# A change to a kernel

A Trainium2 kernel in raw Bass. Each change is traced through the code before it is run; then its result is given, and at the end why.

## The inputs

From the reference program:

~~~python
D_MODEL = 1024
BATCH = 1
SEQ = 512
DEPTH = 1
N_META = 16
GRID_W = 64
Q_BLOCK = 128
ROPE_THETA = 10000.0
MLA_HEADS = 4
Q_LORA = 256
KV_LORA = 128
NOPE_DIM = 128
ROPE_DIM = 64
V_DIM = 128
QK_DIM = NOPE_DIM + ROPE_DIM
GQA_HEADS = 4
GQA_KV_HEADS = 2
GQA_DIM = 128
AXIAL_HALF = GQA_DIM // 2
MLA_WIDTH = MLA_HEADS * V_DIM
GQA_WIDTH = GQA_HEADS * GQA_DIM
MIX_WIDTH = MLA_WIDTH + GQA_WIDTH
IN_SPLITS = (Q_LORA, KV_LORA, ROPE_DIM, GQA_HEADS * GQA_DIM, GQA_KV_HEADS * GQA_DIM, GQA_KV_HEADS * GQA_DIM)
IN_COLS = sum(IN_SPLITS)
IN_OFFSETS = tuple(int(o) for o in np.cumsum(IN_SPLITS)[:-1])
N_EXPERTS = 32
TOP_K = 4
D_FF = D_MODEL
SWIGLU_LIMIT = 7.0
SWIGLU_ALPHA = 1.702
RMS_EPS = 1e-6
LN_EPS = 1e-5
DEEPNORM_ALPHA = (2.0 * DEPTH) ** 0.25
DEEPNORM_BETA = (8.0 * DEPTH) ** -0.25
CHUNK = 64
N_PREV_CHUNKS = 8
BAND = (N_PREV_CHUNKS + 1) * CHUNK
HEAD_DIM = 64
H_A = 8
H_B = 4
V_DIM_B = 2 * HEAD_DIM
W_A = H_A * HEAD_DIM
QK_B = H_B * 2 * HEAD_DIM
REL_CLIP = 128
def setup_inputs(seed=0):
    out = dict(first_inputs(seed))
    for name, value in second_inputs(seed + 1).items():
        if name != "x":
            out[name + "_2"] = value
    return out
def setup_inputs(seed=0):
    import zlib
    import numpy as np
    out = dict(_drawn_inputs(seed))
    spreads = {}
    factors = {'b_router': 3.862,
     'b_gate_up': 8.0,
     'b_down': 5.836,
     'b_gate_2': 6.491,
     'rel_bias_2': 3.876,
     'lambda_q1_2': 8.0,
     'lambda_k1_2': 8.0,
     'lambda_q2_2': 64.0,
     'lambda_k2_2': 51.616,
     'subln_g_2': 5.459,
     'ln1_b_2': 2.712,
     'ln2_b_2': 2.797}
    for name, (base, spread) in spreads.items():
        noise = np.random.default_rng([zlib.crc32(name.encode()), seed]).standard_normal(out[name].shape)
        drawn = base * np.exp(spread * noise) if base else spread * noise
        out[name] = __import__('jax').numpy.asarray(drawn.astype(out[name].dtype))
    for name, factor in factors.items():
        out[name] = (out[name] * factor).astype(out[name].dtype)
    return out
~~~

## The kernel

This version passes the check below. Parts that the changes do not touch are left out, as marked.

~~~python
import math
from contextlib import ExitStack
import concourse.bass as bass
from concourse import mybir
F32 = mybir.dt.float32
I32 = mybir.dt.int32
U32 = mybir.dt.uint32
F32R = mybir.dt.float32r
ALU = mybir.AluOpType
ACT = mybir.ActivationFunctionType
AX = mybir.AxisListType
P = 128
D = 1024
KD = D // P
S = 512
NT = S // P
META = 16
L = S + META
LH = L // 2
QLORA, KVLORA, ROPE, NOPE, VDIM = 256, 128, 64, 128, 128
HM = 4
HG, HKV = 4, 2
# ... lines 23 to 25 left out
E, TOPK = 32, 4
T = 128
EMBED_ORDER = (4, 0, 1, 2, 3)
XTRA = (S * TOPK - E) // T
ITEMS = E + XTRA
# ... lines 31 to 37 stand in the diff
SW = 4096
NW, NH = 3, 2
PIECES = 4
SPLIT_A = ((4, 0), (5, 6), (6, 11))
SPLIT_B = ((7, 0), (8, 8))
# ... lines 43 to 45 left out
DH = 64
# ... lines 47 to 52 left out
CHAINS = {
    "turned_psum": [("hT_psum", 9), ("oT_psum", 8), ("h1T_psum", 8), ("x2T_psum", 8), ("o2T_psum", 8),
# ... lines 55 to 67 left out
    "copied_act": [("z_raw", 14), ("vg_raw", 5), ("qr_raw", 4), ("qn_out", 4), ("v_out", 5), ("va2_out", 4),
                   ("qa2_out", 4), ("ka2_out", 4), ("qb2_out", 4), ("kb2_out", 4), ("vb2_out", 4)],
# ... lines 70 to 74 left out
    "ln_out": [("ln0_out", 5)] + [(f"ln{n}_out", 4) for n in (1, 2, 3)] + [("ln4_out", 8)],
    "ln_gb": [(f"ln{n}_gb", 32) for n in range(5)],
    "misc_act": [("sines", 2), ("gate_exp", 4), ("lam_exp", 1), ("gT_out", 1)],
    "partner_dve": [("rope_sin", 14), ("rope2_sin", 8)],
# ... lines 79 to 87 left out
    "rope_pool": [("rope_done", 14), ("rope2_done", 8)],
}
for _t in range(4):
    CHAINS[f"tile{_t}_moved"] = [(f"x{_t}_in", 16), (f"h1_{_t}_out", 16),
                                 (f"x2_{_t}_out", 16), (f"x2_{_t}_back", 16)]
# ... lines 93 to 101 left out
def build(nc, A, out):
    ctx = ExitStack()
    with ctx:
# ... lines 105 to 115 left out
        PS = ctx.enter_context(nc.psum_tensor("PS", [P, 8, 512], F32))
        ring_at = -(-nc.sbuf_base // 32) * 32
        ring = sb("ring", [P, 2 * CS * BW])
# ... lines 119 to 136 left out
        ident, permG, permB, triu, ones = (cm[:, i, :] for i in range(5))
        EPS_LN, EPS_1, EPS_2, INV, SGN = (colc[:, i:i + 1] for i in range(5))
        TOKID1, PAD1, PMOD = colc[:, 6:10], colc[:, 10:11], colc[:, 11:12]
        def v(at, *shape, parts=P, of=act):
            n = 1
            for x in shape:
                n *= x
            a = of[0:parts, at:at + n]
            if len(shape) == 2:
                a = a.rearrange("p (a b) -> p a b", a=shape[0])
            if len(shape) == 3:
                a = a.rearrange("p (a b c) -> p a b c", a=shape[0], b=shape[1])
            return a
        def part(at, *shape, parts=P):
            return v(at, *shape, parts=parts, of=act_parts)
        HN = v(0, 5, D)
        HT = v(5120, KD, L)
        qnT = v(5120, HM, S)
        knT = v(7168, HM, L)
        qaT = v(9344, 2, S)
        kvaT = v(10368, L)
        kpe, kpe_all = v(10896, L, parts=ROPE), v(10896, L)
        qgT = v(11424, HG, S)
        kgT = v(13472, HKV, L)
        V = v(14528, 5, HM * VDIM)
        Vg = v(17088, 5, HKV * VDIM)
        qrT, qrT_all = v(18368, HM, S, parts=ROPE), v(18368, HM, S)
        Pb = v(20416, 2, L)
        PTb = v(21472, 2, 5 * P)
        sqb = v(20416, 2, 1024)
        cosM, sinM = v(22752, L, parts=ROPE), v(23280, L, parts=ROPE)
        cosG, sinG = v(23808, L), v(24336, L)
        rb = v(24864, 2, L)
# ... lines 170 to 175 stand in the diff
        wqb = ring[:, 20480:22016].rearrange("p (k c) -> p k c", k=2)
        wkvb = ring[:, 22016:23040]
        w_o_s = ring[:, 12288:20480].rearrange("p (k c) -> p k c", k=KD)
        w_o_lo = ring_parts[:, 12288:20480].rearrange("p (k c) -> p k c", k=KD)
        w_o_hi = [part(at, D) for at in (5120, 6144, 7168, 8192, 14528, 15552, 18368, 19392)]
        H1 = ring[:, 20480:24576].rearrange("p (t d) -> p t d", t=NT)
# ... lines 182 to 233 left out
        W1 = [ring[:, c * BW:(c + 1) * BW] for c in range(CH)]
        W1lo = [nc.alloc_sbuf_tensor_at(f"low{c}", [P, BW], F32R, offset=ring_at + 4 * BW * c)[:, :] for c in range(CH)]
        W1hi = [part(12288 + c * BW, BW) for c in range(CS)]
        XN = v(0, NT, D)
        qa2, ka2 = v(8192, 4, S), v(10240, 4, S)
        va2 = v(12288, NT, S)
        qb2, kb2 = v(14336, 4, S), v(16384, 4, S)
        vb2 = v(18432, NT, S)
        e1b = v(20480, 2, S)
        e2b = v(21504, 2, S)
        pt2 = v(22528, 2, S)
# ... lines 245 to 251 stand in the diff
        W2 = [ring[:, i * SW:(i + 1) * SW] for i in range(NW)]
        W2lo = [ring_parts[:, i * SW:(i + 1) * SW] for i in range(NW)]
        W2hi = [ring_parts[:, (NW + i) * SW:(NW + i + 1) * SW] for i in range(NH)]
        X2hi = part(4096, KD, S)
# ... lines 256 to 270 left out
        def slot_used(n):
            kind, c = plan_block2()[n]
            return {"in": (f"{('qa2', 'ka2', 'va2', 'qb2', 'kb2', 'vb2', 'gate0', 'gate0', 'gate1', 'gate1')[c % 10]}"
# ... lines 274 to 277 left out
        lamv = sb("lamv", [P, 4, DH])
# ... lines 279 to 289 left out
        def past(name, value):
            on, base = BASE.get(name, (name, 0))
            return sem[on], base + value
        def signal(name, by=1):
            given[name] = given.get(name, 0) + by
            return sem[BASE.get(name, (name, 0))[0]]
        def latest(name):
            return past(name, given[name])
        def put(name, b):
            on = signal(name)
            where[name, given[name]] = b
            return on
        def bank_of(name, n):
            return PS[:, where[name, n], :]
        @block.tensor
        def _(eng):
# ... lines 306 to 310 left out
            def mm(o, lhsT, rhs, first=True, last=True, **kw):
                return eng.matmul(o, lhsT, rhs, start=first, stop=last, **kw)
            def turn(src, name, freed, n=P, ident_n=P):
# ... lines 314 to 316 left out
                for j, s_ in enumerate(src):
                    ins = eng.transpose(PS[:, b, j * P:j * P + n], s_, ident[0:n, 0:n])
# ... lines 319 to 341 left out
            zb = [(ZQA, P, 0, S), (ZQA + P, P, 0, S), (ZKVA, P, 0, LH), (ZKVA, P, LH, L),
                  (ZKPE, ROPE, 0, LH), (ZKPE, ROPE, LH, L)]
            zb += [(ZQG + h * P, P, 0, S) for h in range(HG)]
            zb += [(ZKG + j * P, P, a, a + LH) for j in range(HKV) for a in (0, LH)]
            def z_block(n):
# ... lines 347 to 351 left out
                for k in range(KD):
                    ins = mm(PS[0:w, b, 0:b_ - a], w_in_s[:, k, c:c + w], HT[:, k, a:b_], k == 0, k == KD - 1)
                ins.then_inc(put("z_psum", b), 1)
            def sum_squares(j):
                eng.wait_ge(*past("squared", j + 1))
                w = S if j == 0 or 3 <= j < 7 else LH
# ... lines 358 to 360 left out
                for m in range(2 if j == 0 else 1):
                    ins = mm(PS[:, b, 0:w], ones, sqb[:, j % 2, m * S:m * S + w], m == 0, m == (j == 0))
                ins.then_inc(put("ss_psum", b), 1)
            def partner(n):
# ... lines 365 to 380 stand in the diff
                mm(PS[0:m.shape[0], b, 0:w], m, src).then_inc(put("rope_psum", b), 1)
            for n in range(7):
                z_block(n)
            for j in range(7):
# ... lines 385 to 387 left out
            for n in range(2):
                partner(n)
            for t in range(5):
# ... lines 391 to 394 left out
                for k in range(KD):
                    ins = mm(PS[0:n, b, 0:HKV * VDIM], HT[:, k, t * P:t * P + n], w_in_s[:, k, ZVG:ZCOLS],
# ... lines 397 to 401 left out
            eng.wait_ge(*past("normed", 1))
            for h in range(HM):
# ... lines 404 to 406 left out
                for k in range(2):
                    ins = mm(PS[0:ROPE, b, :], wqb[:, k, h * QK + NOPE:(h + 1) * QK], qaT[:, k, :], k == 0, k == 1)
                ins.then_inc(put("qr_psum", b), 1)
            for h in range(HM):
# ... lines 411 to 413 left out
                for k in range(2):
                    ins = mm(PS[:, b, :], wqb[:, k, h * QK:h * QK + NOPE], qaT[:, k, :], k == 0, k == 1)
                ins.then_inc(put("qn_psum", b), 1)
            for n in range(2, 6):
                partner(n)
            eng.wait_ge(*past("normed", 3))
            for h in range(HM):
                for a in range(2):
# ... lines 422 to 424 left out
                    ins = mm(PS[:, b, 0:LH], wkvb[:, h * 256:h * 256 + NOPE], kvaT[:, a * LH:(a + 1) * LH])
                    ins.then_inc(put("kn_psum", b), 1)
            wv = wkvb.rearrange("p (h c) -> p h c", h=HM)[:, :, NOPE:]
            for t in range(5):
# ... lines 429 to 432 left out
                mm(PS[0:n, b, :].rearrange("p (h c) -> p h c", h=HM), kvaT[:, t * P:t * P + n], wv).then_inc(
                    put("v_psum", b), 1)
            def scores(u):
# ... lines 436 to 442 left out
                for a in range(2):
# ... lines 444 to 446 left out
                    keys = slice(a * LH, (a + 1) * LH)
                    if h < HM:
                        mm(PS[:, b, 0:LH], qnT[:, h, t * P:(t + 1) * P], knT[:, h, keys], True, False)
                        ins = mm(PS[:, b, 0:LH], qrT_all[:, h, t * P:(t + 1) * P], kpe_all[:, keys], False, True)
                    else:
                        ins = mm(PS[:, b, 0:LH], qgT[:, h - HM, t * P:(t + 1) * P], kgT[:, (h - HM) // 2, keys])
                ins.then_inc(put("s_psum", b), 1)
            def turn_probs(u):
# ... lines 455 to 463 left out
                eng.transpose(PS[0:META, b1, 0:P], Pb[:, u % 2, 4 * P:L], ident).then_inc(put("pT_psum", b1), 1)
            def attend(u):
# ... lines 466 to 473 left out
                for j in range(5):
                    g = (h - HM) // 2
                    val = V[:, j, h * P:(h + 1) * P] if h < HM else Vg[:, j, g * P:(g + 1) * P]
                    ins = mm(PS[:, b, 0:P], PTb[:, u % 2, j * P:(j + 1) * P], val, j == 0, j == 4)
# ... lines 478 to 481 left out
                     ("oT_out", NT * g + t + 1))
            U = (HM + HG) * NT
            for u in range(U + 2):
                if u == HM * NT:
# ... lines 486 to 493 stand in the diff
                    attend(u - 2)
                if 18 <= u < 22:
                    turn_heads1(0, u - 18)
            def turn_tile(t):
# ... lines 498 to 501 left out
            def router(t):
# ... lines 503 to 508 left out
                for k in range(KD):
                    ins = mm(PS[:, b, 0:E], H1T[:, k, t * P:(t + 1) * P], wr[:, k, :], k == 0, k == KD - 1)
                ins.then_inc(put("logits_psum", b), 1)
            def project(g, t):
                eng.wait_ge(*past("oT_out", NT * g + t + 1))
                rows = slice(t * P, (t + 1) * P)
                for hf in range(2):
# ... lines 516 to 519 left out
                    for k in range(4 * g, 4 * g + 4):
                        if t == 0 and hf == 0:
                            eng.wait_ge(*past("wo_low", k + 1))
                        mm(PS[:, b, :], oThi[:, k, rows], w_o_hi[k][:, cols], k == 4 * g, False)
                        mm(PS[:, b, :], oThi[:, k, rows], w_o_lo[:, k, cols], False, False)
                        ins = mm(PS[:, b, :], oTlo[g][:, k - 4 * g, rows], w_o_hi[k][:, cols], False, k == 4 * g + 3)
# ... lines 526 to 541 left out
            def ranks(t):
                eng.wait_ge(*past("tile_routed", 3 * t + 3))
                for s_ in range(t + 1):
                    mm(PS[:, rank_bank, t * E:(t + 1) * E], triu if s_ == t else ones, Mm[:, s_, :], s_ == 0, s_ == t)
# ... lines 546 to 551 left out
            for t in range(NT):
                ins = mm(PS[0:E, rank_bank, 256:257], Mm[:, t, :], ones[:, 0:1], t == 0, t == NT - 1)
# ... lines 554 to 558 left out
            mm(PS[:, b, 0:E], xc.to_broadcast([E, P]), triu[0:E, 0:E])
            ins = mm(PS[0:E, b, 64:65], triu[0:E, 0:E], xc)
# ... lines 561 to 565 left out
            mm(PS[:, b, 0:17], ones[0:E, :], Fm[:, 0:17]).then_inc(put("extra_psum", b), 1)
# ... lines 567 to 607 left out
            def base(n):
# ... lines 609 to 615 left out
                mm(PS[:, b, :], GT[:, t, :], bd3[:, hf * 512:(hf + 1) * 512]).then_inc(put("base_psum", b), 1)
# ... lines 617 to 694 left out
            def mm3(o, lhsT, rhs, first, last):
# ... lines 696 to 698 left out
                return mm(o, ll, rh, False, last)
# ... lines 700 to 723 left out
            for c, name in enumerate(("qa2", "ka2"), 1):
                w = slot(c)
                for f in range(4):
                    b = next_bank()
                    eng.wait_ge(*free[b])
                    free[b] = past(f"{name}_out", f + 1)
                    product(b, w, block_of(f), X2, ALL, KD).then_inc(put(f"{name}_psum", b), 1)
            def beside(n):
                g, piece = n // 2, range(4 * (n % 2), 4 * (n % 2) + 4)
                name, f, b = ("qb2", "kb2", "vb2", "gate0", "gate0")[g // 4], g % 4, 6 + g % 2
                w = slot(3 + g // 4)
                if n % 2 == 0:
                    eng.wait_ge(*free[b])
                    free[b] = past(f"{name}_out" if g < 12 else "gate0_raw", f + 1 if g < 16 else f + 5)
# ... lines 738 to 743 left out
            def scores_a(q):
# ... lines 745 to 749 left out
                for e in range(2):
                    rows = slice(DH * e, DH * (e + 1))
                    mm(PS[:, e, 0:n], qa2[rows, pair, t * P:(t + 1) * P], ka2[rows, pair, 0:n]).then_inc(
# ... lines 753 to 762 left out
            def attend_a(q):
                pair, t = q // NT, q % NT
                eng.wait_ge(*past("pTa_out", q + 1))
                eng.wait_ge(*free[4])
                free[4] = past("oa_out", 2 * q + 2)
                for e in range(2):
                    h = 2 * pair + e
                    for j in range(t + 1):
# ... lines 771 to 783 stand in the diff
            for q in range(UA + 1):
                if q < UA:
# ... lines 786 to 793 stand in the diff
                    attend_a(q - 2)
            def scores_b(u):
                h, t = u // NT, u % NT
                n = (t + 1) * P
                cur[0] += cur[0] % 2
                for m in range(2):
# ... lines 800 to 802 left out
                    mm(PS[:, b, 0:n], qb2[m * DH:(m + 1) * DH, h, t * P:(t + 1) * P],
                              kb2[m * DH:(m + 1) * DH, h, 0:n]).then_inc(put("sb_psum", b), 1)
# ... lines 805 to 812 left out
            def attend_b(u):
# ... lines 814 to 820 left out
                for j in range(t + 1):
                    ins = mm(PS[:, b, 0:P], pt2[:, u % 2, j * P:(j + 1) * P], vb2[:, j, h * P:(h + 1) * P],
                             j == 0, j == t)
                ins.then_inc(put("ob_psum", b), 1)
            def turn_heads(g):
                for t in range(NT):
# ... lines 827 to 830 left out
                    for j in range(4):
                        ins = eng.transpose(PS[:, b, j * P:(j + 1) * P], XN[:, t, (4 * g + j) * P:(4 * g + j + 1) * P],
# ... lines 833 to 835 left out
            eng.wait_ge(*past("rope2_done", 8))
# ... lines 837 to 848 left out
            for br_ in range(2):
# ... lines 850 to 858 left out
                for f in range(KD):
                    b = next_bank()
                    eng.wait_ge(*free[b])
                    free[b] = past(f"branch{br_}_out", f + 1)
# ... lines 863 to 943 left out
        def _(eng):
# ... lines 945 to 955 left out
            for t in range(NT):
                eng.dma_start(HN[:, t, :], A["x"][0, t * P:(t + 1) * P, :]).then_inc(signal(f"x{t}_in", 16), 16)
# ... lines 958 to 967 left out
            eng.dma_start(wqb, A["w_q_b"][0].rearrange("(k p) c -> p k c", p=P)).then_inc(signal("wq_in", 16), 16)
            eng.dma_start(wkvb, A["w_kv_b"][0]).then_inc(signal("wq_in", 16), 16)
            eng.dma_start(v(22752, 2, L, parts=ROPE), A["c_rope_m"]).then_inc(signal("rope_in", 16), 16)
            eng.dma_start(v(23808, 2, L), A["c_rope_g"]).then_inc(signal("rope_in", 16), 16)
# ... lines 972 to 977 stand in the diff
            eng.dma_start(chunk_place(3), chunk_src(0, 3)).then_inc(sem["expert_in3"], 16)
            eng.wait_ge(*past("o_ready", 32))
            eng.dma_start(ln1G, A["ln1_g"].to_broadcast([P, D])).then_inc(signal("ln1_gb", 16), 16)
            eng.dma_start(ln1B, A["ln1_b"].to_broadcast([P, D])).then_inc(signal("ln1_gb", 16), 16)
            for m, name in enumerate(("q1", "k1", "q2", "k2")):
                eng.dma_start(lamv[:, m, :], A[f"lambda_{name}_2"].to_broadcast([P, DH])).then_inc(
# ... lines 984 to 1036 left out
            src = {"in": lambda c: col(c),
# ... lines 1038 to 1042 left out
            for n, (kind, c) in enumerate(plan_block2()):
                if n == NW:
                    eng.wait_ge(sem["added"], (n_extra + E + 1) * 16)
                    for t in range(NT):
                        eng.dma_start(XN[:, t, :], acc_d[t * P:(t + 1) * P, :]).then_inc(signal(f"sum{t}_in", 16), 16)
                    for t in range(NT):
                        eng.wait_ge(*past("ln2_out", t + 1))
                        eng.dma_start(x2_d[t * P:(t + 1) * P, :], XN[:, t, :]).then_inc(signal(f"x2_{t}_out", 16), 16)
# ... lines 1051 to 1056 left out
                eng.dma_start(slot2(n), src[kind](c)).then_inc(signal(f"slot{n % NW}_in", 16), 16)
                if n == 11:
                    for t in range(NT):
                        eng.wait_ge(*past("o2T_psum", NT + t + 1))
                        eng.wait_ge(*past(f"x2_{t}_out", 16))
                        eng.dma_start(XN[:, t, :], x2_d[t * P:(t + 1) * P, :]).then_inc(
# ... lines 1063 to 1067 left out
        def _(eng):
# ... lines 1069 to 1100 left out
            def raw(n):
# ... lines 1102 to 1105 left out
                elif n < 4:
                    A_(kvaT[:, (n - 2) * LH:(n - 1) * LH], b[:, 0:LH], ACT.Copy).then_inc(signal("z_raw"), 1)
                elif n < 6:
                    A_(kpe[:, (n - 4) * LH:(n - 3) * LH], b[0:ROPE, 0:LH], ACT.Copy).then_inc(signal("z_raw"), 1)
                elif n < 10:
                    A_(qgT[:, n - 6, :], b, ACT.Copy).then_inc(signal("z_raw"), 1)
                else:
                    j = n - 10
                    A_(kgT[:, j // 2, j % 2 * LH:(j % 2 + 1) * LH], b[:, 0:LH], ACT.Copy).then_inc(signal("z_raw"), 1)
            def rms_std(j):
# ... lines 1116 to 1118 left out
                if j >= 2:
                    eng.wait_ge(*past("normed", j - 1))
                A_(rb[:, j % 2, 0:w], b[:, 0:w], ACT.Sqrt, scale=1.0 / dim, bias=EPS_1).then_inc(signal("rms_std"), 1)
# ... lines 1122 to 1128 left out
            for t in range(5):
                n = P if t < NT else META
                eng.wait_ge(*past("vg_psum", t + 1))
                A_(Vg[0:n, t, :], bank_of("vg_psum", t + 1)[0:n, 0:HKV * VDIM], ACT.Copy).then_inc(
# ... lines 1133 to 1200 left out
            A_(S2, maskb, ACT.Sin).then_inc(signal("sines"), 1)
            A_(C2, maskb, ACT.Sin, scale=0.5).then_inc(signal("sines"), 1)
# ... lines 1203 to 1213 left out
            def turned_tile(t):
# ... lines 1215 to 1218 left out
                eng.dma_start(h1_d[t * P:(t + 1) * P, :], H1[:, t, :]).then_inc(signal(f"h1_{t}_out", 16), 16)
# ... lines 1220 to 1298 left out
            def split_weights(n):
                eng.wait_ge(*past(f"slot{n % NW}_in", 16 * (n // NW + 1)))
# ... lines 1301 to 1303 left out
            def split_piece(n, m):
                cols = slice(m * SW // PIECES, (m + 1) * SW // PIECES)
                if m == 0:
                    eng.wait_ge(*past(f"slot{n % NW}_in", 16 * (n // NW + 1)))
# ... lines 1308 to 1315 left out
            kept = {"qa2": qa2, "ka2": ka2, "va2": va2, "qb2": qb2, "kb2": kb2, "vb2": vb2}
            def keep(name, f):
                eng.wait_ge(*past(f"{name}_psum", f + 1))
                A_(kept[name][:, f, :], bank_of(f"{name}_psum", f + 1), ACT.Copy,
                   scale=DH ** -0.5 if name == "qa2" else 1.0).then_inc(signal(f"{name}_out"), 1)
# ... lines 1321 to 1345 left out
            def out_a(q):
# ... lines 1347 to 1349 left out
                if q == 0:
                    for t_ in range(NT):
                        eng.wait_ge(*past(f"x2_{t_}_out", 16))
                for e in range(2):
# ... lines 1354 to 1359 stand in the diff
                    probs_a(q)
                if q >= 2:
                    out_a(q - 2)
# ... lines 1363 to 1368 stand in the diff
            def probs_b(u):
                n = (u % NT + 1) * P
                eng.wait_ge(*past("maxb", u + 1))
                eng.wait_ge(*(past("pTb_psum", u - 1) if u >= 2 else past("pTa_psum", 2 * UA)))
                for m, e in enumerate((e1b, e2b)):
                    b = bank_of("sb_psum", 2 * u + m + 1)
                    A_(e[:, u % 2, 0:n], b[:, 0:n], ACT.Exp, scale=DH ** -0.5,
                              bias=small[:, 2 * (u % 2) + m:2 * (u % 2) + m + 1],
                              accum_out=small[:, 4 + 2 * (u % 2) + m:5 + 2 * (u % 2) + m]).then_inc(signal("expb"), 1)
            def square_b(u):
# ... lines 1379 to 1384 left out
                A_(XN[:, t, 512 + h * P:512 + (h + 1) * P], b[:, 0:P], ACT.Copy).then_inc(signal("ob_raw"), 1)
# ... lines 1386 to 1391 left out
            for u in range(UB + 2):
# ... lines 1393 to 1400 left out
                for n, at in SPLIT_B:
                    if at <= u < at + PIECES:
                        split_piece(n, u - at)
# ... lines 1404 to 1443 left out
            for t in range(NT):
                ln_std(4, t + 1, t)
                for hf in range(2):
                    cols = slice(hf * 512, (hf + 1) * 512)
                    eng.wait_ge(*past("ln4_out", 2 * t + hf + 1))
                    eng.dma_start(out[0, t * P:(t + 1) * P, cols], XN[:, t, cols]).then_inc(signal("result_out", 16), 16)
            eng.wait_ge(*past("result_out", 32 * NT))
        @block.vector
        def _(eng):
# ... lines 1453 to 1469 left out
            def affine(X, G, B, n_ln, t, pieces=1, to=None):
# ... lines 1471 to 1482 left out
                for o, x, b in zip(ends, parts_, shifts):
                    stt(o, x, rst[0:n, t:t + 1], b, ALU.mult, ALU.add).then_inc(signal(f"ln{n_ln}_out"), 1)
# ... lines 1485 to 1496 left out
            for n, t in enumerate(EMBED_ORDER):
                eng.wait_ge(*past(f"x{t}_in", 16))
# ... lines 1499 to 1506 left out
            tt(HT[:, :, S:L], bank_of("hT_psum", 1)[:, 0:KD * META].rearrange("p (k s) -> p k s", k=KD),
               across(embc[:, 0:KD]), ALU.mult).then_inc(signal("dve_step"), 1)
            eng.wait_ge(*latest("dve_step"))
            tt(HT[:, :, S:L], HT[:, :, S:L], across(embc[:, KD:2 * KD]), ALU.add).then_inc(signal("hT_dve"), 1)
            for k in range(1, KD, 2):
                eng.wait_ge(*past("hT_psum", k + 2))
                ts(HT[:, k, 0:S], bank_of("hT_psum", k + 2), embc[:, k:k + 1], embc[:, KD + k:KD + k + 1], ALU.mult,
                   ALU.add).then_inc(signal("hT_dve"), 1)
            def job(j):
                if j == 0:
                    return [qaT[:, 0, :], qaT[:, 1, :]], [gq[:, 0:1], gq[:, 1:2]], 2
                if j < 3:
                    return [kvaT[:, (j - 1) * LH:j * LH]], [gq[:, 2:3]], 2 + j
                if j < 7:
                    return [qgT[:, j - 3, :]], [gq[:, 3:4]], 4 + j
                m = j - 7
                return [kgT[:, m // 2, m % 2 * LH:(m % 2 + 1) * LH]], [gq[:, 4:5]], 4 + j
# ... lines 1524 to 1533 left out
            def scale(j):
# ... lines 1535 to 1537 left out
                eng.wait_ge(*past("rms_std", j + 1))
                eng.reciprocal(rb[:, j % 2, 0:w], rb[:, j % 2, 0:w]).then_inc(signal("dve_step"), 1)
                eng.wait_ge(*latest("dve_step"))
                for m, (x, g) in enumerate(zip(xs, gs)):
                    ins = stt(x, x, g, rb[:, j % 2, 0:w], ALU.mult, ALU.mult)
# ... lines 1543 to 1559 stand in the diff
            for j in range(11):
                square(j)
                if j:
                    scale(j - 1)
# ... lines 1564 to 1568 left out
            eng.wait_ge(*latest("normed"))
            for n in range(2, 6):
                rope_sine(n)
            for n in range(2 * HM):
                eng.wait_ge(*past("kn_psum", n + 1))
                eng.tensor_copy(knT[:, n // 2, n % 2 * LH:(n % 2 + 1) * LH], bank_of("kn_psum", n + 1)[:, 0:LH]).then_inc(
                    signal("kn_out"), 1)
            def row_max(u):
# ... lines 1577 to 1581 left out
                eng.tensor_reduce(small[:, 2 + u % 2:3 + u % 2], PS[:, b - 1:b + 1, 0:LH], AX.XY, ALU.max).then_inc(
# ... lines 1583 to 1607 left out
            U = (HM + HG) * NT
            for u in range(U + 1):
# ... lines 1610 to 1617 left out
                if u - 1 in WO_AT:
                    w_o_low(WO_AT.index(u - 1))
# ... lines 1620 to 1622 left out
            def projected(g, t):
                for hf in range(2):
# ... lines 1625 to 1627 left out
                    stt(x, bank_of("mix_psum", n + 1), rst[:, 4 * g + t:4 * g + t + 1], x, ALU.mult, ALU.add).then_inc(
# ... lines 1629 to 1636 left out
            def lam_dots():
                eng.wait_ge(*past("lam_in", 80))
                for m in range(2):
# ... lines 1640 to 1642 left out
                    eng.tensor_reduce(small[:, 42 + m:43 + m], lamv[:, 2 * m, :], AX.X, ALU.add).then_inc(
# ... lines 1644 to 1646 left out
            def routed_tile(t):
# ... lines 1648 to 1651 left out
                tt(lg[:, t, :], bank_of("logits_psum", t + 1)[:, 0:E], br, ALU.add).then_inc(signal("tile_routed"), 1)
# ... lines 1653 to 1664 left out
                eng.tensor_reduce(Mm[:, t, :], OH[:, chosen, :].rearrange("p k e -> p e k"), AX.X, ALU.add).then_inc(
# ... lines 1666 to 1702 left out
            eng.tensor_reduce(Gf, GM.rearrange("p (t k) e -> p t e k", k=TOPK), AX.X, ALU.add).then_inc(signal("gated"), 1)
# ... lines 1704 to 1708 left out
            eng.tensor_reduce(xc, xt2, AX.X, ALU.add).then_inc(signal("extras"), 1)
# ... lines 1710 to 1714 left out
            tt(R2, rank.rearrange("p (t e) -> p t e", t=NT), a32.rearrange("p (o e) -> p o e", o=1)
                      .to_broadcast([P, NT, E]), ALU.add).then_inc(signal("ranked"), 1)
# ... lines 1717 to 1723 left out
            tt(pinc, pinc, xc, ALU.add).then_inc(signal("dve_step"), 1)
            eng.wait_ge(*latest("dve_step"))
            ts(Fm[:, 0:16], iotas[0:E, 0:16], pinc, None, ALU.is_ge).then_inc(signal("extra_of"), 1)
            ts(Brow, Brow, float(T * E - T), None, ALU.add).then_inc(signal("dve_step"), 1)
# ... lines 1728 to 1731 left out
            tt(R2, R2, ge, ALU.add).then_inc(signal("dve_step"), 1)
# ... lines 1733 to 1738 left out
            eng.tensor_reduce(posf, GM, AX.X, ALU.add).then_inc(signal("dve_step"), 1)
# ... lines 1740 to 1778 left out
            ts(tl_i[:, :], listed[:, 0:ITEMS + 1], -1.0, 0.0, ALU.add, ALU.max).then_inc(signal("tokens_listed"), 1)
            ts(pad, listed[:, 0:ITEMS + 1], 0.0, PAD1, ALU.is_equal, ALU.mult).then_inc(signal("dve_step"), 1)
            eng.wait_ge(*latest("dve_step"))
            stt(to_i[:, :], listed[:, 0:ITEMS + 1], -1.0, pad, ALU.add, ALU.add).then_inc(signal("places_listed"), 1)
            eng.tensor_copy(slot_gate, listed[:, I1:2 * I1]).then_inc(signal("gates_listed"), 1)
            eng.wait_ge(*latest("gates_listed"))
            tt(slot_gate, slot_gate, listed[:, 2 * I1:3 * I1], ALU.add).then_inc(signal("gates_listed"), 1)
# ... lines 1786 to 1798 left out
            ts(lamn, lamn, -LAM_INIT, None, ALU.add).then_inc(signal("dve_step"), 1)
# ... lines 1800 to 1804 left out
            def base(n):
                x = H1[:, n // 2, n % 2 * 512:(n % 2 + 1) * 512]
                eng.wait_ge(*past(f"h1_{n // 2}_out", 16))
                eng.wait_ge(*past("base_psum", n + 1))
                stt(x, x, ALPHA, bank_of("base_psum", n + 1), ALU.mult, ALU.add).then_inc(signal("based"), 1)
# ... lines 1810 to 1879 left out
            for t in range(NT):
                eng.wait_ge(*past(f"sum{t}_in", 16))
# ... lines 1882 to 1888 left out
            def biased(q):
                pair, t = q // NT, q % NT
                n, c = (t + 1) * P, 2 * (q % 2)
                if t == 0:
                    eng.wait_ge(*past(f"bias{pair}_in", 32))
# ... lines 1894 to 1897 left out
                tt(e, PS[:, 0:2, 0:n], bias_of[pair % 2][:, :, S - n:S], ALU.add).then_inc(signal("sa_biased"), 1)
# ... lines 1899 to 1914 left out
            for q in range(UA + 1):
                if q < UA:
                    biased(q)
                if q:
# ... lines 1919 to 1930 stand in the diff
            def masked(u):
                n = (u % NT + 1) * P
                eng.wait_ge(*(past("expb", 2 * u - 2) if u >= 2 else past("proba", 2 * (UA - 1 + u))))
                eng.wait_ge(*past("sb_psum", 2 * u + 2))
                b = where["sb_psum", 2 * u + 2]
                eng.memset(PS[0:DH, b - 1:b + 1, n - DH:n], NEG).then_inc(signal("sb_masked"), 1)
# ... lines 1937 to 1940 left out
                ts(small[:, 2 * (u % 2):2 * (u % 2) + 2], small[:, 32:34], -DH ** -0.5, None, ALU.mult).then_inc(
                    signal("maxb"), 1)
            def mix_b(u):
# ... lines 1944 to 1954 left out
                stt(e1, e1, small[:, c + 4:c + 5], e2, ALU.mult, ALU.add).then_inc(signal("probb"), 1)
# ... lines 1956 to 1962 left out
            def scale_heads():
# ... lines 1964 to 1966 left out
                for t in range(NT):
                    x = XN[:, t, 512:].rearrange("p (h c) -> p h c", h=HB)
# ... lines 1969 to 1977 left out
            for u in range(UB + 2):
# ... lines 1979 to 1985 left out
                for n, at in SPLIT_B:
                    if at < u <= at + PIECES:
                        split_piece(n, u - at - 1)
# ... lines 1989 to 1991 left out
            for br_ in range(2):
# ... lines 1993 to 1995 left out
                for f in range(KD):
                    eng.wait_ge(*past(f"branch{br_}_psum", f + 1))
                    eng.wait_ge(*past(f"gate{br_}_out", f + 1))
                    tt((M2, G2)[br_][:, f, :], bank_of(f"branch{br_}_psum", f + 1), G2[:, f, :], ALU.mult).then_inc(
                        signal(f"branch{br_}_out"), 1)
# ... lines 2001 to 2009 left out
            for hf in range(2):
                for t in range(NT):
                    x = XN[:, t, hf * 512:(hf + 1) * 512]
                    eng.wait_ge(*past(f"x2_{t}_back", 16))
                    eng.wait_ge(*past("mix2_psum", NT * hf + t + 1))
                    stt(x, x, ALPHA, bank_of("mix2_psum", NT * hf + t + 1), ALU.mult, ALU.add).then_inc(
# ... lines 2016 to 2026 left out
            for half in range(2):
# ... lines 2028 to 2037 left out
                for n in range(2 * NT):
# ... lines 2039 to 2041 left out
                    stt(x, x, (ALPHA, 1.0)[half], bank_of("ff2_psum", 8 * half + n + 1), ALU.mult, ALU.add).then_inc(
# ... lines 2043 to 2050 left out
        def _(eng):
            tt, ts = eng.tensor_tensor, eng.tensor_scalar
            def shift(X, B, n_ln, nt):
                eng.wait_ge(*past(f"ln{n_ln}_gb", 32))
                for t in range(nt):
                    n = P if t < NT else META
                    eng.wait_ge(*past(f"ln{n_ln}_scaled", t + 1))
                    tt(X[0:n, t, :], X[0:n, t, :], B[0:n, :], ALU.add).then_inc(signal(f"ln{n_ln}_out"), 1)
# ... lines 2059 to 2065 left out
            for t in range(NT + 1):
                if t < NT:
                    tt(HN[:, t, :], HN[:, t, :], lnG, ALU.mult).then_inc(signal("h0_grown"), 1)
                if t:
                    eng.wait_ge(*past("h0_grown", t))
                    tt(HN[:, t - 1, :], HN[:, t - 1, :], lnB, ALU.add).then_inc(signal("h0_scaled"), 1)
            eng.wait_ge(*past("rope_in", 32))
            for n in range(14):
# ... lines 2074 to 2083 left out
                elif n < 10:
                    eng.wait_ge(*past("normed", n - 2))
                    x, c = qgT[:, n - 6, :], cosG[:, 0:S]
                else:
                    eng.wait_ge(*past("normed", n - 2))
# ... lines 2089 to 2093 left out
                tt(t1b[0:pn, 0:w], x, c, ALU.mult).then_inc(signal("pool_step"), 1)
                eng.wait_ge(*latest("pool_step"))
                eng.wait_ge(*past("rope_sin", n + 1))
                tt(x, t1b[0:pn, 0:w], kpe_sin[:, n, :] if n < 2 else rb[0:pn, n % 2, 0:w], ALU.add).then_inc(
# ... lines 2098 to 2102 left out
            eng.tensor_copy(maskb, hank.bitcast(I32)).then_inc(signal("pool_step"), 1)
            eng.wait_ge(*latest("pool_step"))
            ts(C2, maskb, INV, None, ALU.mult).then_inc(signal("pool_step"), 1)
            eng.wait_ge(*latest("pool_step"))
            ts(S2, C2, 0.15915494309189535, ROUND, ALU.mult, ALU.add).then_inc(signal("pool_step"), 1)
            eng.wait_ge(*latest("pool_step"))
            ts(S2, S2, ROUND, None, ALU.subtract).then_inc(signal("pool_step"), 1)
            eng.wait_ge(*latest("pool_step"))
            for part in TWO_PI_PARTS:
                ts(maskb, S2, -part, None, ALU.mult).then_inc(signal("pool_step"), 1)
                eng.wait_ge(*latest("pool_step"))
                tt(C2, C2, maskb, ALU.add).then_inc(signal("pool_step"), 1)
                eng.wait_ge(*latest("pool_step"))
            ts(maskb, C2, PI, -PI, ALU.min, ALU.max).then_inc(signal("angles"), 1)
# ... lines 2117 to 2123 left out
            ts(S2, S2, SGN, None, ALU.mult).then_inc(signal("pool_step"), 1)
            eng.wait_ge(*latest("pool_step"))
            tt(C2, C2, C2, ALU.mult).then_inc(signal("pool_step"), 1)
            eng.wait_ge(*latest("pool_step"))
            ts(C2, C2, -2.0, 1.0, ALU.mult, ALU.add).then_inc(signal("angles_done"), 1)
# ... lines 2129 to 2131 left out
            ts(up, up, 1.0, None, ALU.add).then_inc(signal("bias_one"), 1)
# ... lines 2133 to 2137 left out
            for t in range(NT):
                eng.wait_ge(*past(f"h1_{t}_out", 16))
# ... lines 2140 to 2154 left out
            def add_product(i):
# ... lines 2156 to 2160 left out
                eng.indirect_dma_start(out=acc_d, out_offset=bass.IndirectOffsetOnAxis(ap=to_c[:, 0:1], axis=0),
                                       in_=yb, in_offset=None, compute_op=ALU.add).then_inc(sem["added"], 16)
# ... lines 2163 to 2186 left out
                with eng.If(o < n_extra):
                    item(o + E)
            add_product(n_extra + E)
            add_product(n_extra + (E + 1))
# ... lines 2191 to 2203 stand in the diff
                eng.dma_start(to[DH:P], src[DH:P]).then_inc(signal(f"bias{pair}_in", 16), 16)
            for to in bias_of:
# ... lines 2206 to 2213 stand in the diff
                    eng.wait_ge(*past("sa_biased", 2 * NT))
                    load_bias(3)
                rotate(n)
            for f in range(KD):
                eng.wait_ge(*past("branch0_out", f + 1))
                eng.wait_ge(*past("branch1_out", f + 1))
                tt(M2[:, f, :], M2[:, f, :], G2[:, f, :], ALU.add).then_inc(signal("merged"), 1)
# ... lines 2221 to 2287 left out
~~~

## The check

Each version is built for the chip and then run in the instruction-level simulator with its race detector on. The run must end, and the outputs must be finite and agree with the reference within bounds. A version can fail by a data race, a semaphore race, a deadlock, NaN or inf, wrong values, a read of memory that it has not written, or a refusal by the build. The simulator fills memory that was never written with NaN and refuses most reads of bytes that still belong to an earlier tile.

## Change 1, to the kernel above

~~~diff
--- before.py
+++ after.py
@@ -31,7 +31,7 @@
 ALPHA = 2.0 ** 0.25
 LN_EPS, RMS1, RMS2 = 1e-5, 1e-6, 1e-5
 NEG = -1e30
-ROPE_AT = (2, 3, 4, 6, 7, 8, 10, 11)
+ROPE_AT = (5, 6, 7, 8, 12, 13, 14, 15)
 BW = 2048
 CH = 12
 CS = 6
@@ -170,6 +170,9 @@
         t1b = v(25920, L)
         kpe_sin = v(4096, 2, LH, parts=ROPE)
         lnG, lnB = v(14528, D), v(15552, D)
+        gqa_rows, partner_rows = v(11424, HG * S + HKV * L), ring[:, 8192:8192 + HG * S + HKV * L]
+        qg_partner = partner_rows[:, 0:HG * S].rearrange("p (h s) -> p h s", h=HG)
+        kg_partner = partner_rows[:, HG * S:].rearrange("p (h s) -> p h s", h=HKV)
         w_in_s = ring[:, 0:KD * ZCOLS].rearrange("p (k c) -> p k c", k=KD)
         oThi = ring_parts[:, 8192:8192 + KD * S].rearrange("p (k s) -> p k s", k=KD)
         oTlo = [part(9216, 4, S), part(22528, 4, S)]
@@ -245,7 +248,7 @@
         e4 = v(20480, 2, 2, S)
         p4 = v(22528, 2, S)
         bias_of = [v(23552, 2, S), v(25600, 2, S)]
-        cosb, sinb = XN[:, 0:2, 512:], XN[:, 2:4, 512:]
+        sinb = XN[:, :, 512:]
         C2, S2 = v(24576, S), v(25088, S)
         hank = v(25600, S)
         maskb = v(26112, S)
@@ -365,16 +368,9 @@
                 if n < 2:
                     eng.wait_ge(*past("z_raw", 6))
                     m, src, w = permG[0:ROPE, 0:ROPE], kpe[:, n * LH:(n + 1) * LH], LH
-                elif n < 6:
+                else:
                     eng.wait_ge(*past("qr_raw", n - 1))
                     m, src, w = permG[0:ROPE, 0:ROPE], qrT[:, n - 2, :], S
-                elif n < 10:
-                    eng.wait_ge(*past("normed", n - 2))
-                    m, src, w = permG, qgT[:, n - 6, :], S
-                else:
-                    eng.wait_ge(*past("normed", n - 2))
-                    j = n - 10
-                    m, src, w = permG, kgT[:, j // 2, j % 2 * LH:(j % 2 + 1) * LH], LH
                 b = next_bank()
                 eng.wait_ge(*free[b])
                 free[b] = past("rope_sin", n + 1)
@@ -486,8 +482,6 @@
                     eng.wait_ge(*past("rope_done", 14))
                 if u < U:
                     scores(u)
-                if u < 8:
-                    partner(6 + u)
                 if 1 <= u <= U:
                     turn_probs(u - 1)
                 if u >= 2:
@@ -771,13 +765,6 @@
                         ins = mm(PS[:, 4, e * DH:(e + 1) * DH], p4[:, e, j * P:(j + 1) * P],
                                  va2[:, j, h * DH:(h + 1) * DH], j == 0, j == t)
                     ins.then_inc(put("oa_psum", 4), 1)
-            def partner2(n):
-                name = "qb2" if n < 4 else "kb2"
-                eng.wait_ge(*past(f"{name}_out", n % 4 + 1))
-                b = 5
-                eng.wait_ge(*free[b])
-                free[b] = past("rope2_sin", n + 1)
-                mm(PS[:, b, :], permB, (qb2 if n < 4 else kb2)[:, n % 4, :]).then_inc(put("rope2_psum", b), 1)
             UA = HA // 2 * NT
             for name in ("qa2", "ka2", "va2"):
                 eng.wait_ge(*past(f"{name}_out", 4))
@@ -786,8 +773,6 @@
                     scores_a(q)
                     for n in beside_a(q):
                         beside(n)
-                    if q in ROPE_AT:
-                        partner2(ROPE_AT.index(q))
                 if 1 <= q <= UA:
                     turn_a(q - 1)
                 if 2 <= q <= UA:
@@ -972,6 +957,10 @@
             eng.dma_start(w_o_s, A["w_o"][0].rearrange("(k p) c -> p k c", p=P)).then_inc(signal("wo_in", 16), 16)
             eng.wait_ge(*past("z_psum", 14))
             eng.wait_ge(*past("vg_psum", 5))
+            eng.wait_ge(*past("normed", 11))
+            for at in range(0, P, 32):
+                eng.dma_start(partner_rows[at:at + 32, :], gqa_rows[at ^ 32:(at ^ 32) + 32, :]).then_inc(
+                    signal("partners_in", 16), 16)
             for c in range(3):
                 eng.dma_start(chunk_place(c), chunk_src(0, c)).then_inc(sem[f"expert_in{c}"], 16)
             eng.wait_ge(*past("rope_done", 14))
@@ -1354,6 +1343,19 @@
                     h, c = 2 * pair + e, 8 + 2 * (q % 2) + e
                     A_(XN[:, t, h * DH:(h + 1) * DH], bank_of("oa_psum", 2 * q + 1)[:, e * DH:(e + 1) * DH], ACT.Copy,
                        scale=small[:, c:c + 1]).then_inc(signal("oa_out"), 1)
+            def partner_rows2(m):
+                x = (qb2, kb2)[m]
+                eng.wait_ge(*past(("qb2_out", "kb2_out")[m], 4))
+                if m == 0:
+                    for t in range(NT):
+                        eng.wait_ge(*past(f"x2_{t}_out", 16))
+                    eng.wait_ge(*past("sinb_zero", NT))
+                else:
+                    eng.wait_ge(*past("rope2_done", 4))
+                for at in (0, DH):
+                    for a, b in ((0, 8), (8, 0)):
+                        eng.dma_start(sinb[at + b:at + b + 8], x[at + a:at + a + 8]).then_inc(
+                            signal(f"partners{m}_in", 16), 16)
             UA = HA // 2 * NT
             for q in range(UA + 1):
                 if q < UA:
@@ -1363,6 +1365,8 @@
                 for n in beside_a(q) if q < UA else ():
                     if n % 2:
                         keep(("qb2", "kb2", "vb2")[n // 8], n // 2 % 4)
+                    if n in (7, 15):
+                        partner_rows2(n // 8)
                 for n, at in SPLIT_A:
                     if at <= q < at + PIECES:
                         split_piece(n, q - at)
@@ -1543,17 +1547,20 @@
                     if m == len(xs) - 1:
                         ins.then_inc(signal("normed"), 1)
             def rope_sine(n):
-                eng.wait_ge(*past("rope_psum", n + 1))
-                b = bank_of("rope_psum", n + 1)
+                if n < 6:
+                    eng.wait_ge(*past("rope_psum", n + 1))
+                    b = bank_of("rope_psum", n + 1)
+                else:
+                    eng.wait_ge(*past("partners_in", 64))
                 if n < 2:
                     o, x, s_ = kpe_sin[:, n, :], b[0:ROPE, 0:LH], sinM[:, n * LH:(n + 1) * LH]
                 elif n < 6:
                     o, x, s_ = rb[0:ROPE, n % 2, 0:S], b[0:ROPE, :], sinM[:, 0:S]
                 elif n < 10:
-                    o, x, s_ = rb[:, n % 2, 0:S], b, sinG[:, 0:S]
+                    o, x, s_ = rb[:, n % 2, 0:S], qg_partner[:, n - 6, :], sinG[:, 0:S]
                 else:
                     a = n % 2 * LH
-                    o, x, s_ = rb[:, n % 2, 0:LH], b[:, 0:LH], sinG[:, a:a + LH]
+                    o, x, s_ = rb[:, n % 2, 0:LH], kg_partner[:, (n - 10) // 2, a:a + LH], sinG[:, a:a + LH]
                 if n >= 4:
                     eng.wait_ge(*past("rope_done", n - 1))
                 tt(o, x, s_, ALU.mult).then_inc(signal("rope_sin"), 1)
@@ -1919,12 +1926,8 @@
                     take_a(q - 1)
                 if q in ROPE_AT:
                     n = ROPE_AT.index(q)
-                    if n >= 2:
-                        eng.wait_ge(*past("rope2_done", n - 1))
-                    else:
-                        eng.wait_ge(*past(f"x2_{2 + n}_out", 16))
-                    eng.wait_ge(*past("rope2_psum", n + 1))
-                    tt(sinb[:, n % 2, :], bank_of("rope2_psum", n + 1), S2, ALU.mult).then_inc(signal("rope2_sin"), 1)
+                    eng.wait_ge(*past(f"partners{n // 4}_in", 64))
+                    tt(sinb[:, n % 4, :], sinb[:, n % 4, :], S2, ALU.mult).then_inc(signal("rope2_sin"), 1)
                 for n, at in SPLIT_A:
                     if at < q <= at + PIECES:
                         split_piece(n, q - at - 1)
@@ -2191,13 +2194,11 @@
             eng.sem_inc(sem["pool_passed"], 1)
             def rotate(n):
                 name, x = ("qb2", qb2[:, n % 4, :]) if n < 4 else ("kb2", kb2[:, n % 4, :])
-                if n < 2:
-                    eng.wait_ge(*past(f"x2_{n}_out", 16))
-                eng.wait_ge(*past(f"{name}_out", n % 4 + 1))
-                tt(cosb[:, n % 2, :], x, C2, ALU.mult).then_inc(signal("pool_step"), 1)
+                eng.wait_ge(*past(f"partners{n // 4}_in", 64))
+                tt(x, x, C2, ALU.mult).then_inc(signal("pool_step"), 1)
                 eng.wait_ge(*latest("pool_step"))
                 eng.wait_ge(*past("rope2_sin", n + 1))
-                tt(x, cosb[:, n % 2, :], sinb[:, n % 2, :], ALU.add).then_inc(signal("rope2_done"), 1)
+                tt(x, x, sinb[:, n % 4, :], ALU.add).then_inc(signal("rope2_done"), 1)
             def load_bias(pair):
                 to, src = bias_of[pair % 2], A["c_bias"][2 * pair:2 * pair + 2].rearrange("h p s -> p h s")
                 eng.dma_start(to[0:DH, :, 0:S - DH], src[0:DH, :, 0:S - DH]).then_inc(signal(f"bias{pair}_in", 16), 16)
@@ -2206,8 +2207,11 @@
                 eng.memset(to[0:DH, :, S - DH:S], NEG).then_inc(signal("bias_masked"), 1)
             load_bias(0)
             load_bias(1)
+            for t in range(NT):
+                eng.wait_ge(*past(f"x2_{t}_out", 16))
+                eng.memset(sinb[:, t, :], 0.0).then_inc(signal("sinb_zero"), 1)
             for n in range(8):
-                if n == 3:
+                if n == 1:
                     eng.wait_ge(*past("sa_biased", NT))
                     load_bias(2)
                 if n == 6:
~~~

### Trace

1. The hunks, in order.
 - `ROPE_AT` becomes (5, 6, 7, 8, 12, 13, 14, 15).
 - New views: `gqa_rows` over act 11424, `partner_rows` over ring 8192, `qg_partner`, `kg_partner`.
 - `sinb` widens to `XN[:, :, 512:]`; `cosb` goes.
 - Tensor: `partner(n)` keeps n < 6, its calls `partner(6 + u)` go, and `partner2` with bank 5 goes.
 - Sync: waits `normed` 11, then issues four 32-partition DMAs signalling `partners_in`.
 - ACT: `partner_rows2(m)` issues four 8-partition DMAs per m, signalling `partners0_in` or `partners1_in`.
 - DVE: `rope_sine` for n >= 6 reads the SBUF copy; block 2 multiplies `sinb` in place.
 - Pool: `rotate` works in place on `x`; four memsets of `sinb` signal `sinb_zero`; `load_bias(2)` moves to n == 1.

2. Extents of the first-block views. `gqa_rows` is 4·512 + 2·528 = 3104 words from 11424 to 14528, exactly `qgT` (11424..13472) followed by `kgT` (13472..14528). `partner_rows` is ring 8192..11296. `w_in_s` has ZCOLS = 256+128+64+512+256+256 = 1472 if it spans all input columns, so it ends at 11776 and covers this region. The sync queue waits `z_psum` 14 and `vg_psum` 5 first, and those are the last readers of `w_in_s` named in the code. That overwrite is ordered.

3. Does the copy read raw or half-rotated rows? It waits `normed` 11, and the eleventh job is `kgT` m = 3, so all jobs have landed. Pool overwrites `x` in place only after `rope_sin` n+1, and for n >= 6 DVE gives that after `past("partners_in", 64)`. Four DMAs of 16 make 64, and the Trainium skill's DMA page says the full increment means that all data landed. Reads therefore finish before the first in-place write.

4. Could `oThi` (ring 8192..12288) be written while `partner_rows` is still read? The tensor engine waits `rope_done` 14 at u = 16, while `turn_heads1(0, u - 18)` starts at u = 18. `rope_done` 14 follows `rope_sin` 14. The `oThi` writers follow those transposes. Closed.

5. Does the new sync wait make a cycle? `normed` 11 depends on z blocks, sums and ACT square roots, none of which needs the later chunk loads. `wqb` and `wkvb` were issued before it. No cycle appears. `rope_psum` now counts 6 instead of 14; some of the chain lines are left out. The contents of `permG` and semaphore creation are left out as well.

6. Removed waits in block 2. The old `rotate` wrote `cosb[:, n % 2, :]` (XN tiles 0 and 1) after both `x2_{n}_out` and `past(f"{name}_out", n % 4 + 1)`. The old DVE write to `sinb` (XN tiles 2 and 3) waited on `x2_{2 + n}_out` and `rope2_psum`. `partner2` gave the latter on the tensor engine after `qb2_out`. Every old write into XN's upper half thus followed tensor work that consumes X2.

7. The new first write to that memory is Pool's: `eng.wait_ge(*past(f"x2_{t}_out", 16))`, then `eng.memset(sinb[:, t, :], 0.0)`. For t = 0 the bytes are XN[:, 0, 512:1024]; for t = 3, XN[:, 3, 512:1024]. Who else reads these? The store reads them, and its completion is the wait. The chain `("x2T_psum", 8)` in `turned_psum` records eight transposed groups of the ln2 result for X2, which the `qa2` and `ka2` products use. Eight groups are two per tile, matching four 128-column blocks each, so the second covers columns 512 to 1024. The call itself is left out, but the result of `ln2` is in XN: it is stored from there to `x2_d`.

8. Question: does `x2_{t}_out` follow the x2T transposes? Its DMA is issued after `eng.wait_ge(*past("ln2_out", t + 1))` and nothing else in that loop; the loop's previous loads wait on `added`. The transposes need the same `ln2_out`, so the store and the transposes are siblings. Store completion says nothing about the tensor engine's transposes of that tile. The overview page of the Trainium skill states that engines run in parallel and are ordered only by semaphores.

9. Could Pool be ordered behind the transposes some other way? Between the last `add_product(n_extra + (E + 1))` and the memset, Pool runs `sem_inc(pool_passed)`, the two NEG memsets, `load_bias(0)` and `load_bias(1)`, and `load_bias` contains no wait. Everything before precedes the sum loads `sum{t}_in` and hence precedes ln2. The only post-ln2 event Pool waits on is `x2_{t}_out`. `partners0_in`, which does depend on `qb2_out`, is waited on in `rotate`, after all four memsets. No edge from x2T to the memset exists in the printed code.

10. How does it behave in time? Pool is idle at its wait while ln2 runs. The tensor engine must transpose a tile in fp32. The store costs a fixed couple of microseconds. For a given tile either order may occur; if the zero lands first, X2 features 512..1023 are lost. Either way a write and a read of the same SBUF bytes are unordered.

11. The later users of `sinb`. ACT's m = 0 copies wait `qb2_out` 4, all `x2_{t}_out` and `sinb_zero` 4, so they follow the memset. m = 1 waits `rope2_done` 4, so the previous contents have been consumed. DVE waits 64 on `partners{n // 4}_in` before its in-place multiply, and Pool waits `rope2_sin` n+1 before the add. `out_a` writes XN columns 0..511 only. These close.

12. Deadlock through `partner_rows2(1)`: ACT stalls until `rope2_done` 4, needing DVE's step q = 8. `beside_a` is left out; with 24 pieces spread over 16 trips n = 15 would come near q = 10, after that step. `load_bias(2)` at n = 1 waits `sa_biased` 4, given at q = 3, before `ROPE_AT`'s 5. No cycle is shown.

13. Operands: the DMA copies are SBUF to SBUF, 8 or 32 partitions in dim 0, fp32 to fp32. DVE inputs start at partition 0. Pool touches only SBUF. All are legal.

14. Weighing: the first-block copy is properly ordered. The block 2 memset writes XN's upper half behind the store alone, without the `qb2_out` order the removed code carried, while transposes may still read it. The missing edge is schedule-independent, so the forecast is a data race. The remaining doubt is the left-out x2T source lines and the unseen chain lines.

Verdict before the run: it fails with a data race (chance of passing: 19 in 100).

### Result

The version failed with a data race.

~~~text
RaceCondition: Single-core race (core 0)
WRITE(act) without proper synchronization with prior op READ(act) which is PE instruction #6413, but this WRITE is only synchronized with PE instructions through #6408.
Prior Instruction I-2209 :  PE Matmult wait:S[mats_in]>=16 out=[dt.float32@PS_set+2560:[[4096, 128], [1, 128]]] in=[dt.float32@cm_set:[[640, 128], [1, 128]], dt.float32@act_set+512:[[26624, 128], [1, 128]]] start_tensor_calc=True stop_tensor_calc=True is_transpose=True tile_size=(128, 128) tile_position=(0, 0) 
Current Instruction I-10566 :  PL Memset wait:S[tile0_moved]>=48 out=[dt.float32@act_set+512:[[26624, 128], [1, 512]]] mode=Const constant=0  update:S[sinb_zero]++1
~~~

## Trying a fix

Steps 7 to 9 found this fault. The `sinb_zero` memset at act+512 is XN tile 0, columns 512..1023; PE #6413, a transpose, still reads it, and Pool is ordered only through #6408. Pool needs `x2T_psum` 8, covering all four tiles.

~~~diff
--- before.py
+++ after.py
@@ -2208,4 +2208,5 @@
             load_bias(0)
             load_bias(1)
+            eng.wait_ge(*past("x2T_psum", 8))
             for t in range(NT):
                 eng.wait_ge(*past(f"x2_{t}_out", 16))
~~~

The eighth `x2T_psum` signal follows every x2T transpose, so each memset comes after the last tensor read of its tile. Those transposes need ln2 and freed banks, likely nothing from Pool after this point, so no cycle is expected. Later PE signals on the shared semaphore follow the counted ones. The residual risk is a fault further on in block 2: left-out `beside_a` could place piece 7 too late for DVE at q = 5. Chance of passing: 80 in 100.

The patched version deadlocked.

~~~text
DeadlockException: Deadlock detected!
simulate(): machine quiescent with 11 timeline(s) still parked — deadlock:
  Core 0: DVE waits for PL, PL waits for DVE.
  The program has branches, so an instruction said to be still to come may never run.
  Core 0: DVE is stuck at I-9402 (EventSemaphore, just before kernel.py:1905): bias3_in (Sem245) is 0 and must be >= 32. PL I-10608 (DMACopy, kernel.py:2204) would add 16, but comes 4 instructions after I-10601, where PL is stuck; 1 more instruction would add to it.
  Core 0: PL is stuck at I-10601 (TensorTensor, kernel.py:2201): partner_dve (Sem115) is 18 and must be >= 19. DVE I-9414 (TensorTensor, kernel.py:1930) would add 1, but comes 7 instructions after I-9402, where DVE is stuck; 3 more instructions would add to it.
[cut]
~~~

### A second try, on top of the first

The first fault is gone: the memset no longer races, and a deadlock that it hid now shows. `bias3_in` is 0 of 32, so DVE is stuck in `biased(12)`, the first trip of pair 3. Pool waits `partner_dve` 19; past the chain's 14 `rope_sin` counts that is `rope2_sin` 5, in `rotate(4)`. The new `ROPE_AT` gives it at q = 12, after `biased(12)`. Pool reaches `load_bias(3)` only at n == 6, behind `rotate(4)` and `rotate(5)`, where the change left it. The load must stand before `rotate(4)` and keep its `sa_biased` 8 wait, given at q = 7, for `bias_of[1]`. At n == 4 both hold, since `rotate(3)` needs q = 8. `load_bias(2)` at n == 1 needs only q = 5 and serves q = 8.

~~~diff
--- before.py
+++ after.py
@@ -2216,5 +2216,5 @@
                     eng.wait_ge(*past("sa_biased", NT))
                     load_bias(2)
-                if n == 6:
+                if n == 4:
                     eng.wait_ge(*past("sa_biased", 2 * NT))
                     load_bias(3)
~~~

After `rotate(3)`, given its sine at q = 8, Pool issues the pair 3 load without needing q = 12, so `biased(12)` can pass and then give `rope2_sin` 5. The `sa_biased` 8 wait still protects `bias_of[1]` from its pair 1 readers. The ACT copies for m = 1 need only `rope2_done` 4, so no new cycle shows. A further fault after q = 12, in places that no run has yet reached, is the remaining risk. Chance of passing: 84 in 100.

The patched version passed the check.

The pass confirms the two repairs together: `past("x2T_psum", 8)` orders the memsets after the transposes, and loading at n == 4 ends the deadlock; the patched version was not run on a chip. This cures both faults and keeps the change. The wait gives up zeroing one tile while PE turns another. A smaller count per tile might serve, but the group order is left out. The first try's doubt over `beside_a` rested on left-out lines, and the deadlock lay elsewhere. The second try's "need only `rope2_done` 4" is too short: the m = 1 copies also wait for `kb2_out` 4, which ACT gives itself in `keep`.

## Why change 1 failed

The rule is the Trainium skill's: engines run in parallel and only semaphores order them. Before the change, the first writes to `cosb` and `sinb` came after `qb2_out`, directly or through `partner2`. The `qb2` products follow the `qa2` and `ka2` products, which use X2, on the tensor engine, so the transposes were over. A chip could zero features 512 to 1023 of X2 before they are turned; whether a given run loses that race was not tested.

The second fault has its own rule: a load must not stand, in its engine's order, behind a wait that can be satisfied only after the load's own reader has passed its wait for that load. The old `ROPE_AT` gave the fifth and sixth sines at q = 7 and q = 8, well before pair 3 began, so loading at n == 6 was safe.

The trace in hindsight. Steps 8 and 9 decided it: the store and the transposes are siblings, and Pool waits on the store alone. The result settles step 7, which inferred the transposes' reads from the count in `("x2T_psum", 8)` because their call is left out.

Step 12 is false in "No cycle is shown". It checked `load_bias(2)` against the new `ROPE_AT` but not `load_bias(3)`, and the run of the first try met that deadlock. The race had been reported first and hid it. Step 12's "24 pieces" spread rested on the left-out `beside_a`; the passing run shows no cycle there.

To carry over. When a change reuses a buffer earlier and drops waits with the code it removes, list every reader of the old contents: a store's completion does not cover another engine reading the same tile when the store and that read are only siblings. When steps of one loop are renumbered, recheck each load placed between them against the step that first waits on it.
